# A change to a kernel

A Trainium2 kernel in raw Bass. Each change is traced through the code before it is run; then its result is given, and at the end why.

## The inputs

From the reference program:

~~~python
D_MODEL = 1024
BATCH = 1
SEQ = 256
DEPTH = 1
CHUNK = 64
LEFT_CHUNKS = 8
BAND = LEFT_CHUNKS + 1
N_HEADS = 16
HEAD_DIM = 64
D_ATTN = N_HEADS * HEAD_DIM
MAX_REL = 128
D_RNN = D_MODEL
N_RG_BLOCKS = 16
RG_BLOCK = D_RNN // N_RG_BLOCKS
CONV_W = 4
RG_C = 8.0
D_FF = ((8 * D_MODEL // 3 + 255) // 256) * 256
IN_COLS = 3 * D_ATTN + 2 * D_RNN + 2 * D_MODEL
EPS = 1e-6
NEG_INF = -1e30
DEPTH_2 = 2
N_MIXERS = 2
DN_HEADS = 8
DN_HEAD_DIM = 128
DN_DIM = DN_HEADS * DN_HEAD_DIM
DN_CONV = 4
DN_CHUNK = 64
DN_IN = 4 * DN_DIM + 2 * DN_HEADS
MB_HEADS = 8
MB_HEAD_DIM = D_MODEL // MB_HEADS
MB_DIM = MB_HEADS * MB_HEAD_DIM
MB_BLOCK = 256
MB_TOPK = 3
MB_QCHUNK = 16
D_FF_2 = 4 * D_MODEL
RMS_EPS = 1e-6
N_DN_LAYERS = (DEPTH_2 + 1) // 2
N_MB_LAYERS = DEPTH_2 // 2
_drawn_inputs = setup_inputs
def setup_inputs(seed=0):
    out = dict(first_inputs(seed))
    for name, value in second_inputs(seed + 1).items():
        if name != "x":
            out[name + "_2"] = value
    return out
def setup_inputs(seed=0):
    import zlib
    import numpy as np
    out = dict(_drawn_inputs(seed))
    spreads = {}
    factors = {'b_merge': 32.961,
     'conv_b': 2.708,
     'b_rg_r': 59.542,
     'b_rg_i': 39.567,
     'mix_norm_g_2': 2.701,
     'dn_out_norm_g_2': 5.394,
     'final_norm_g_2': 7.711,
     'mlp_norm_g_2': 8.0}
    for name, (base, spread) in spreads.items():
        noise = np.random.default_rng([zlib.crc32(name.encode()), seed]).standard_normal(out[name].shape)
        drawn = base * np.exp(spread * noise) if base else spread * noise
        out[name] = __import__('jax').numpy.asarray(drawn.astype(out[name].dtype))
    for name, factor in factors.items():
        out[name] = (out[name] * factor).astype(out[name].dtype)
    return out
~~~

## The kernel

This version passes the check below. Parts that the changes do not touch are left out, as marked.

~~~python
from contextlib import ExitStack
import concourse.bass as bass
from concourse import mybir
F32 = mybir.dt.float32
F32R = mybir.dt.float32r
ALU = mybir.AluOpType
ACT = mybir.ActivationFunctionType
AX_X = mybir.AxisListType.X
P = 128
D = 1024
TOK = 256
KB = D // P
TT = TOK // P
SLOTS = 3
CW = 2048
NCOL = CW // KB
# ... lines 17 to 21 left out
SEGMENTS = [
# ... lines 23 to 34 left out
NVEC = sum(n for _, n in VECTORS)
class Segment:
    def __init__(self, name, first, n):
        self.name, self.first, self.n = name, first, n
def plan():
    out, at = {}, 0
# ... lines 41 to 44 left out
class Step:
    def __init__(self, seg, j, i):
        self.seg, self.j, self.i = seg, j, i
        self.base = seg.first + j
        self.slot = self.base % SLOTS
    def _plus(self, n, per):
        return n if self.i is None else self.i * per + n
    @property
    def rel(self):
        return self._plus(self.j, SLOTS)
    def rel_at(self, off):
        return self._plus(self.j + off, SLOTS)
    def count(self, off=0):
        return self._plus(self.base + 1 + off, SLOTS)
    def local(self, off=0, per=1):
        return self._plus((self.j + 1) * per + off, SLOTS * per)
    def uses(self, ahead=0, per=1):
        return self._plus(((self.base + ahead) // SLOTS + 1) * per, per)
def steps(eng, seg, body, head=0, tail=0):
    for j in range(head):
        body(Step(seg, j, None))
    turns = (seg.n - head - tail) // SLOTS
    at = head
    if turns >= 2:
        with eng.Fori(0, turns, 1) as i:
            for j in range(SLOTS):
                body(Step(seg, head + j, i))
        at += turns * SLOTS
    for j in range(at, seg.n):
        body(Step(seg, j, None))
class Chain:
    def __init__(self, sem):
        self.sem, self.n = sem, 0
    def __call__(self, ins):
        self.n += 1
        ins.then_inc(self.sem, 1)
        return self.n
    def wait(self, eng, n=None):
        eng.wait_ge(self.sem, self.n if n is None else n)
def build(nc, a):
    seg = plan()
    K1 = 1024
    base = -(-nc.sbuf_base // 64) * 64
    def sb(name, shape, dt, kib):
        return nc.alloc_sbuf_tensor_at(name, shape, dt, offset=base + int(kib * K1) // 32 * 32)
    RC = sb("RC", [P, 4], F32, 111.3)
    SDC = sb("SDC", [P, 4], F32, 111.4)
    G23 = sb("G23", [P, KB], F32, 111.5)
    W2 = sb("W2", [P, KB, 2], F32, 111.6)
    Z = 111.75
    RAW = sb("RAW", [P, SLOTS, CW], F32, 0)
    WH = sb("WH", [P, SLOTS, CW], F32R, 24)
    WL = sb("WL", [P, SLOTS, CW], F32R, 48)
    H = sb("H", [P, KB, TOK], F32, 72)
    XHL = sb("XHL", [P, 2, KB, TOK], F32R, 80)
    XH, XL = XHL[:, 0], XHL[:, 1]
    XN = sb("XN", [P, KB, TOK], F32, 96)
    VEC = sb("VEC", [P, NVEC], F32, 104)
# ... lines 103 to 108 left out
    WBA = sb("WBA", [P, KB, 16], F32, 109)
    EPSC = sb("EPSC", [P, 1], F32, 109.5)
# ... lines 111 to 113 left out
    SUM = sb("SUM", [P, 4], F32, 109.9)
    RSUM = sb("RSUM", [P, 4], F32, 110)
    AROW = sb("AROW", [P, 8], F32, 110.1)
    DTB = sb("DTB", [P, 8], F32, 110.2)
# ... lines 118 to 126 left out
    BIAS = sb("BIAS", [P, 16, TOK], F32, Z + 24)
    OH = sb("OH", [P, KB, TOK], F32R, Z + 64.25)
    OL = sb("OL", [P, KB, TOK], F32R, Z + 72.25)
    XR = sb("XR", [P, KB, TOK + 3], F32, Z + 56)
# ... lines 131 to 173 left out
    ext_dram = nc.dram_tensor("bias_rows", [16, 384], F32, kind="Internal").ap()
    vec_at, at = {}, 0
    for name, n in VECTORS:
        vec_at[name] = at
        at += n
    def vec(name, j):
        return VEC[:, bass.ds(j + vec_at[name], 1)]
    with ExitStack() as ctx:
        PS = ctx.enter_context(nc.psum_tensor("PS", [P, 8, 512], F32))
        def sem(name):
# ... lines 184 to 189 stand in the diff
        freed = [sem(f"freed{s}") for s in range(SLOTS)]
        names = """rows_scaled vec_in wri_in kq_done tr_done on2 tab_in ext_ready ext_out bias_in row_in out_done const wri_zero
          bias_masked sq_done sq_added sum_done sd_done second_in rc_ready
          rows_ready rh_ready xh_ready xl_ready rows_done h4 h2 prep gab_done sg_in zs_done xout scored
          shifted exped scaled turned pt_ready pv_done oh_done ol_done conv_done rg_done gates_done th_done
          ea_done mu_ready rt_done ri_done scanned gl_done hs_ready yh_done y_done mix_ready mh_done ml_done
          dve pool sg_done hp_done hh_done hl_done tap0 tap1 tap2 tap3 tapped silu_done ba_done beta_done
# ... lines 197 to 203 stand in the diff
        def cols(w, c0, n=NCOL):
            return w.rearrange("(k p) n -> p k n", p=P)[:, :, bass.ds(c0, n)]
        def rows(w, r0):
            return w.rearrange("(k p) n -> p k n", p=P)[:, bass.ds(r0, KROWS), :]
        def source(name, rel):
            if name in ("xr", "qk", "v", "gr", "gab"):
                first = {"xr": 3072, "qk": 0, "v": 2048, "gr": 4096, "gab": 5120}[name]
                return cols(a["w_in"], rel * NCOL + first)
            if name == "dq" or name == "dz":
                return cols(a["dn_w_in"], rel * NCOL + (3072 if name == "dz" else 0))
            if name == "mv":
                return cols(a["mb_w_in"], rel * NCOL + 2048)
            if name == "mq":
                return cols(a["mb_w_in"], (rel % 2) * D + (rel // 2) * NCOL)
            if name in ("u0", "u1"):
                return cols(a["mlp_w_up"][int(name[1])], rel * NCOL)
            if name in ("w0", "w1"):
                return rows(a["mlp_w_down"][int(name[1])], rel * KROWS)
            if name == "fo":
                return rows(a["w_ffn_out"], rel * KROWS)
            w = {"fi": "w_ffn_in_pairs", "ao": "w_attn_out", "ro": "w_rnn_out", "wo": "w_o", "do": "dn_w_out", "mo": "mb_w_out"}
            return cols(a[w[name]], rel * NCOL)
        def fetch(eng, st):
            if st.i is not None or st.base >= SLOTS:
                eng.wait_ge(lo_done, st.count(-SLOTS))
            name = st.seg.name
# ... lines 230 to 235 stand in the diff
            return None if st.i is None and st.base + SLOTS - 1 >= TOTAL else SLOTS - 1
        def split_hi(act, st, ahead="next"):
            n = ahead_of(st) if ahead == "next" else ahead
            if n is None:
                return
            k = slot_of(st, n)
            act.wait_ge(raw_in[k], st.uses(n, 16))
            if st.i is not None or st.base + n >= SLOTS:
                act.wait_ge(mm_done, st.count(n - SLOTS))
            act.activation(WH[:, k], RAW[:, k], ACT.Copy).then_inc(hi_done, 1)
        def split_lo(dve, st, ahead="next"):
            n = ahead_of(st) if ahead == "next" else ahead
            if n is None:
                return
            k = slot_of(st, n)
            dve.wait_ge(hi_done, st.count(n))
            dve.tensor_tensor(WL[:, k], RAW[:, k], WH[:, k].bitcast(F32), ALU.subtract).then_inc(lo_done, 1)
        def product(pe, out, wh, wl, xh, xl, start, stop):
            pe.matmul(out, wh, xh, start=start, stop=False, skip_group_check=True)
            pe.matmul(out, wh, xl, start=False, stop=False, skip_group_check=True)
            return pe.matmul(out, wl, xh, start=False, stop=stop, skip_group_check=True)
        def bank_free(pe, st):
            if st.i is not None or st.base >= SLOTS:
                pe.wait_ge(freed[st.slot], st.uses(-SLOTS))
        def multiply(pe, st, xh, xl, pieces=None, tokens_out=False, between=None):
            pe.wait_ge(lo_done, st.count())
# ... lines 262 to 264 left out
            for b in range(2):
# ... lines 266 to 268 left out
                part = slice(b * P, b * P + P)
# ... lines 270 to 276 left out
            mm.then_inc(mm_done, 1)
# ... lines 278 to 283 left out
        def multiply_wide(pe, st, pieces=None, between=None):
            pe.wait_ge(lo_done, st.count())
# ... lines 286 to 288 left out
            for b in range(2):
# ... lines 290 to 292 left out
                part = slice(b * P, b * P + P)
# ... lines 294 to 300 left out
            mm.then_inc(mm_done, 1)
# ... lines 302 to 305 left out
        def multiply_rows(pe, st, ready):
            pe.wait_ge(lo_done, st.count())
            pe.wait_ge(s_.hl_done, ready)
            h = WH[:, st.slot].rearrange("p (k n) -> p k n", k=KROWS)
            l = WL[:, st.slot].rearrange("p (k n) -> p k n", k=KROWS)
            first = st.i is None and st.j == 0
# ... lines 312 to 315 left out
            for k, b in order:
                xh = HH[:, bass.ds(st.rel * KROWS + k, 1), :].rearrange("p k t -> p (k t)")
                xl = HL[:, bass.ds(st.rel * KROWS + k, 1), :].rearrange("p k t -> p (k t)")
                mm = product(pe, PS[:, b // 2, (b % 2) * TOK:(b % 2 + 1) * TOK],
                             h[:, k, b * P:(b + 1) * P], l[:, k, b * P:(b + 1) * P], xh, xl,
                             first and k == 0 and b % 2 == 0, last and k == KROWS - 1)
                if last and b % 2 and b < KB - 1 and k == KROWS - 1:
                    mm.then_inc(s_.rows_done, 1)
            mm.then_inc(mm_done, 1)
        def uses_upto(sg, k):
            return sum(1 for c in range(sg.first + sg.n) if c % SLOTS == k)
        def banks_free(pe, sg):
            for k in range(SLOTS):
# ... lines 329 to 336 stand in the diff
                return G23[:, j:j + 1]
            return vec(*[("norm_mix_g", j), ("norm_ffn_g", j), None, ("mlp_norm_g_2", j), ("mix_norm_g_2", 8 + j),
                         ("mlp_norm_g_2", 8 + j), ("final_norm_g_2", j)][m])
        def wait_h(eng, m, p):
            src = SOURCE[m]
            if src is None:
                eng.wait_ge(x_in[p], 16)
            elif src in h4_no:
                if p < SLOTS:
                    eng.wait_ge(freed[p], uses_upto(seg[src], p))
                else:
                    eng.wait_ge(s_.h4, h4_no[src])
            else:
                c = seg[src].first + p
                eng.wait_ge(freed[c % SLOTS], c // SLOTS + 1)
# ... lines 352 to 355 left out
        def squares(act, m, p):
            act.activation(XN[:, 2 * p:2 * p + 2], H[:, 2 * p:2 * p + 2], ACT.Square).then_inc(s_.sq_done, 1)
        def norm_high(act, m, p, squares=squares):
            wait_h(act, m, p)
            if m != FINAL:
                for j in (2 * p, 2 * p + 1):
                    ins = act.activation(XH[:, j], H[:, j], ACT.Copy, scale=weight(m, j))
# ... lines 363 to 365 left out
        def norm_low(dve, m, p):
# ... lines 367 to 370 left out
            ins.then_inc(s_.xl_ready, 1)
        def norm_add(pool, pc, m):
            pool.wait_ge(s_.sq_done, 4 * m + 2)
            pc(pool.tensor_tensor(XN[:, 0:2], XN[:, 0:2], XN[:, 2:4], ALU.add))
            pool.wait_ge(s_.sq_done, 4 * m + 4)
            pc(pool.tensor_tensor(XN[:, 4:6], XN[:, 4:6], XN[:, 6:8], ALU.add))
            pc.wait(pool)
            pc(pool.tensor_tensor(XN[:, 0:2], XN[:, 0:2], XN[:, 4:6], ALU.add))
            pc.wait(pool)
            pool.tensor_tensor(XN[:, 0], XN[:, 0], XN[:, 1], ALU.add).then_inc(s_.sq_added, 1)
        def norm_sums(pe, m):
            if m == FINAL:
                for j in range(KB):
                    if j % 2 == 0:
                        pe.wait_ge(s_.sq_done, 4 * m + j // 2 + 1)
                    mm = pe.matmul(PS[:, 4, 0:TOK], ONES[:], XN[:, j], start=(j == 0), stop=(j == KB - 1))
            elif m == 2:
                pe.wait_ge(s_.sq_done, 4 * m + 4)
# ... lines 389 to 392 left out
            else:
                pe.wait_ge(s_.sq_added, m + 1 - (m > 2))
# ... lines 395 to 397 left out
        def norm_root(act, m):
            act.wait_ge(s_.sum_done, m + 1)
            if m == 2:
                act.activation(SDC[:, 0:2], PS[:, 4, 0:4].rearrange("p (c x) -> p c x", x=2)[:, :, 0], ACT.Sqrt,
                               bias=EPSC[:], scale=1.0 / D).then_inc(s_.sd_done, 1)
                act.wait_ge(s_.second_in, 1)
                act.activation(SDC[:, 2:4], SDC[:, 2:4], ACT.Sqrt, bias=EPSC[:], scale=1.0 / D).then_inc(s_.sd_done, 1)
            elif m == FINAL:
                act.activation(RH[:], PS[:, 4, 0:TOK], ACT.Sqrt, bias=EPSC[:], scale=1.0 / D).then_inc(s_.sd_done, 1)
            else:
                act.activation(SDC[:, 0:2], PS[:, sums_bank(m), 0:2], ACT.Sqrt, bias=EPSC[:], scale=1.0 / D).then_inc(s_.sd_done, 1)
# ... lines 409 to 413 left out
        def norm_point(pe, m, at):
            if at == SUMS_AT[m]:
                norm_sums(pe, m)
            if at == ROWS_AT[m]:
                norm_rows(pe, m)
        def norm_scale(dve, ch, m):
            if m == 2:
                dve.wait_ge(s_.sd_done, 3)
                ch(dve.reciprocal(RC[:, 2:4], SDC[:, 0:2]))
                ch.wait(dve)
                ch(dve.tensor_tensor(SDC[:, 2:4], RC[:, 2:4], RC[:, 2:4], ALU.mult))
                ch.wait(dve)
# ... lines 426 to 429 left out
                ch.wait(dve)
# ... lines 431 to 438 left out
            ch.wait(dve)
            if m in (3, 5):
                ch(dve.tensor_tensor(RSTD[:], RSTD[:], RSTD[:], ALU.mult))
                ch.wait(dve)
        def by_rows(n):
            return RSTD[:, None, :].to_broadcast([P, n, TOK])
        def scale_rows(dve, sg, m):
            for b in range(4):
                if b < 3:
                    dve.wait_ge(s_.rows_done, 3 * h4_no[sg.name] - 2 + b)
                else:
                    dve.wait_ge(mm_done, sg.first + sg.n)
# ... lines 451 to 457 left out
        def add_rows(pool, sg):
            for b in range(4):
# ... lines 460 to 462 left out
                if b < SLOTS:
                    ins.then_inc(freed[b], sum(1 for c in range(sg.first, sg.first + sg.n) if c % SLOTS == b))
# ... lines 465 to 483 left out
        def attn_shift(dve, ch, n):
# ... lines 485 to 496 left out
            for e in range(2):
                for t, w in ((0, P), (1, TOK)):
                    ch.wait(dve, ch.n - 3)
                    ch(dve.tensor_reduce(out=NMX[:, 2 * e + t:2 * e + t + 1], in_=PR[:, e, P * t:P * t + w],
                                         axis=AX_X, op=ALU.max))
            ch.wait(dve)
            dve.tensor_scalar(NMX[:], NMX[:], -SCALE[True] if moba else -1.0, None, ALU.mult).then_inc(s_.shifted, 1)
        def attn_exp(act, n):
            act.wait_ge(s_.shifted, n + 1)
            for e in range(2):
                for t, w in ((0, P), (1, TOK)):
                    i = 2 * e + t
                    pr = PR[:, e, P * t:P * t + w]
                    act.activation(pr, pr, ACT.Exp, bias=NMX[:, i:i + 1], scale=SCALE[True] if n >= 8 else 1.0,
                                   accum_out=SUM[:, i:i + 1]).then_inc(s_.exped, 1)
        def attn_scale(dve, ch, n):
            dve.wait_ge(s_.exped, 4 * n + 4)
            ch(dve.reciprocal(RSUM[:], SUM[:]))
            ch.wait(dve)
# ... lines 516 to 529 left out
        def attn_pt(act, n):
            act.wait_ge(s_.turned, n + 1)
            for e in range(2):
                act.activation(turned_to(n)[:, e], PS[:, 5 + e, 0:384], ACT.Copy).then_inc(s_.pt_ready, 1)
        def attn_pv(pe, n):
# ... lines 535 to 539 left out
            for e, (_, _, _, vc, out) in enumerate(heads(n)):
                pt = turned_to(n)
                first, past, own = (queries(pt[:, e, P * b:P * b + P], n) for b in range(3))
# ... lines 543 to 546 left out
        def out_blocks(n):
            if n < 8:
                return slice(n, n + 1), PS[:, 7, 0:TOK].rearrange("p (c t) -> p c t", c=1)
            return slice(2 * (n - 8), 2 * (n - 8) + 2), PS[:, OUTB[n - 8], :].rearrange("p (c t) -> p c t", c=2)
        def attn_oh(act, n):
            act.wait_ge(s_.pv_done, n + 1)
            b, ps = out_blocks(n)
            act.activation(OH[:, b], ps, ACT.Copy).then_inc(s_.oh_done, 1)
        def attn_ol(dve, n):
            dve.wait_ge(s_.oh_done, n + 1)
            b, ps = out_blocks(n)
            dve.tensor_tensor(OL[:, b], ps, OH[:, b].bitcast(F32), ALU.subtract).then_inc(s_.ol_done, 1)
# ... lines 559 to 562 left out
            return Step(seg["mq"], t, None) if t < 8 else Step(seg["mv"], t - 8, None)
        def two(ap):
            return ap.rearrange("p (c t) -> p c t", c=2)
        def bank(st):
            return two(PS[:, st.slot, :])
        @block.sync
# ... lines 569 to 576 stand in the diff
            sp.wait_ge(s_.out_done, 64)
        @block.gpsimd
        def _(pool):
            pc = Chain(s_.pool)
            pc(pool.memset(ONES[:], 1.0))
            pool.memset(EPSC[:], EPS).then_inc(s_.const, 1)
            pc(pool.memset(WRI[:], 0.0))
            pool.memset(XR[:, :, 0:3], 0.0).then_inc(s_.wri_zero, 1)
            pc(pool.memset(IDENT[:], 0.0))
            pc.wait(pool)
            pool.affine_select(out=IDENT[:], in_=IDENT[:], compare_op=ALU.not_equal, fill=1.0, base=0,
                               pattern=[[-1, P]], channel_multiplier=1).then_inc(s_.const, 1)
# ... lines 589 to 602 stand in the diff
            pc(pool.tensor_copy(NALI[:], iot[:]))
            pc.wait(pool)
            pool.affine_select(out=NALI[:], in_=NALI[:], compare_op=ALU.is_ge, fill=NEG, base=P,
                               pattern=[[-1, TOK]], channel_multiplier=1).then_inc(s_.const, 1)
            for j in range(KB):
                if j % 2 == 0:
                    c = seg["xr"].first + j // 2
                    pool.wait_ge(freed[c % SLOTS], c // SLOTS + 1)
                pc(pool.tensor_scalar(XN[:, j], XR[:, j, 0:TOK], vec("conv_w", j), vec("conv_b", j), ALU.mult, ALU.add))
                for t in range(1, 4):
                    pc.wait(pool)
                    pc(pool.tensor_scalar(TAP[:, 0], XR[:, j, t:t + TOK], vec("conv_w", 8 * t + j), 1.0, ALU.mult, ALU.mult))
                    pc.wait(pool)
                    ins = pool.tensor_tensor(XN[:, j], XN[:, j], TAP[:, 0], ALU.add)
                    if t < 3:
                        pc(ins)
# ... lines 619 to 624 stand in the diff
            for j in range(KB):
                pool.wait_ge(s_.gates_done, 2 * j + 2)
                pc(pool.tensor_tensor(RI[:, j], RI[:, j], XN[:, j], ALU.mult))
            pc.wait(pool)
            for h in range(2):
                pool.wait_ge(s_.rt_done, h + 1)
                hb = slice(4 * h, 4 * h + 4)
                pool.tensor_tensor(RI[:, hb], RI[:, hb], MU[:, hb], ALU.mult).then_inc(s_.ri_done, 1)
            pool.wait_ge(s_.gl_done, 1)
            for p in range(4):
                pool.wait_ge(s_.scanned, 2 * p + 2)
                blk = slice(2 * p, 2 * p + 2)
                pool.tensor_tensor(XN[:, blk], XN[:, blk], GR[:, blk], ALU.mult).then_inc(s_.hs_ready, 1)
# ... lines 638 to 642 left out
            pc.wait(pool)
            pc(pool.affine_select(out=TRI[:], in_=TRI[:], compare_op=ALU.is_ge, fill=0.0, base=0,
                                  pattern=[[1, P]], channel_multiplier=-1))
            pc(pool.affine_select(out=NEGL[:], in_=NEGL[:], compare_op=ALU.is_gt, fill=NEG, base=0,
                                  pattern=[[-1, P]], channel_multiplier=1))
            pc(pool.affine_select(out=NEGU[:], in_=NEGU[:], compare_op=ALU.is_ge, fill=NEG, base=0,
                                  pattern=[[1, P]], channel_multiplier=-1))
            for l in range(7):
# ... lines 651 to 653 left out
                pc.wait(pool)
                pc(pool.affine_select(out=m[:, :, 0, :], in_=m[:, :, 0, :], compare_op=ALU.is_ge, fill=0.0, base=-w,
                                      pattern=[[-2 * w, P // (2 * w)], [0, w]], channel_multiplier=1))
                pc.wait(pool)
# ... lines 658 to 661 left out
            pool.wait_ge(mm_done, seg["fo"].first + seg["fo"].n)
            pc.wait(pool)
            pool.memset(UQ[:, :, 0:3], 0.0).then_inc(s_.uq_zero, 1)
            def last_tap(st):
# ... lines 666 to 670 left out
                pool.tensor_tensor(TAP2[:], UQ[:, bass.ds(st.rel_at(-1) * 2, 2), 3:TOK + 3], w, ALU.mult).then_inc(s_.tap3, 1)
                pool.wait_ge(s_.tap2, st.local(-2, 2))
                pool.wait_ge(s_.tap3, st.local(-1))
                pool.tensor_tensor(y, y, TAP2[:], ALU.add).then_inc(s_.tapped, 1)
            steps(pool, seg["dq"], lambda st: last_tap(st) if st.i is not None or st.j else None, head=3, tail=3)
            last_tap(Step(seg["dq"], seg["dq"].n, None))
            for g in range(4):
                am = AM[:, 4 * g:4 * g + 4]
                pool.wait_ge(s_.d_done, 2 * g + 1)
                pool.tensor_tensor(am, am, BETA[:, 4 * g:4 * g + 4, None].to_broadcast([P, 4, P]), ALU.mult).then_inc(s_.ab_done, 1)
            pool.wait_ge(s_.rh_ready, 1)
            pool.wait_ge(s_.xl_ready, 12)
            pool.wait_ge(s_.ba_done, 1)
            pc(pool.tensor_tensor(H[:], H[:], RH[:, None, :].to_broadcast([P, KB, TOK]), ALU.mult))
            pc.wait(pool)
            pool.tensor_tensor(H[:], H[:], VEC[:, fg:fg + KB, None].to_broadcast([P, KB, TOK]), ALU.mult).then_inc(s_.h2, 1)
            for l in range(7):
                for g in range(4):
# ... lines 689 to 696 left out
                    pool.tensor_tensor(CM[:, 4 * g:4 * g + 4], AM[:, 4 * g:4 * g + 4],
                                       LM[:, l, None, :].to_broadcast([P, 4, P]), ALU.mult).then_inc(s_.c_done, 1)
            pool.wait_ge(s_.zs_done, 4)
            pool.tensor_scalar(ZS[:], ZS[:], vec("dn_out_norm_g_2", 0), 1.0, ALU.mult, ALU.mult).then_inc(s_.zg_done, 1)
            norm_add(pool, pc, 3)
            add_rows(pool, seg["w0"])
            norm_add(pool, pc, 4)
            norm_add(pool, pc, 5)
            add_rows(pool, seg["w1"])
        def hidden_hi(act, st, width):
            k = slot_of(st, -1)
            act.activation(hid(HH, st, width), HP[:, k, 0:width * TOK].rearrange("p (c t) -> p c t", c=width),
                           ACT.Copy).then_inc(s_.hh_done, 1)
        def hid(t, st, width):
            return t[:, bass.ds(st.rel_at(-1) * width, width), :]
        def hidden_lo(dve, st, width, earlier):
            k = slot_of(st, -1)
            dve.wait_ge(s_.hh_done, st.local(earlier - 1))
            dve.tensor_tensor(hid(HL, st, width), HP[:, k, 0:width * TOK].rearrange("p (c t) -> p c t", c=width),
                              hid(HH, st, width).bitcast(F32), ALU.subtract).then_inc(s_.hl_done, 1)
        HBASE = {"fi": 0, "u0": 22, "u1": 38}
        def silu_ready(act, st):
            act.wait_ge(freed[slot_of(st, -1)], st.uses(-1))
        def squares_ready(earlier):
            def ready(act, st):
                act.wait_ge(s_.hp_done, st.local(earlier - 1))
            return ready
        @block.scalar
# ... lines 725 to 741 stand in the diff
                for e in range(2):
                    act.dma_start(WRI[64 * e:64 * e + 64, r, :, 64 * e:64 * e + 64],
# ... lines 744 to 751 stand in the diff
                act.wait_ge(s_.gates_done, 2 * j + 1)
                act.activation(RR[:, j], RR[:, j], ACT.Exp, scale=NSP8[:, j:j + 1]).then_inc(s_.ea_done, 1)
            def root(h):
                act.wait_ge(s_.mu_ready, h + 1)
                act.activation(MU[:, 4 * h:4 * h + 4], MU[:, 4 * h:4 * h + 4], ACT.Sqrt).then_inc(s_.rt_done, 1)
# ... lines 757 to 762 left out
            def merge_gate(c):
                st = Step(seg["gab"], c, None)
                act.wait_ge(freed[st.slot], st.uses())
                for j in (2 * c, 2 * c + 1):
                    ins = sigmoid(GAB[:, j], GAB[:, j], vec("b_merge", j))
# ... lines 768 to 777 stand in the diff
                split_hi(act, st)
                gate_pair(st.j)
            for st in (Step(seg["v"], j, None) for j in range(4)):
                split_hi(act, st)
                if st.j == 0:
                    for b in range(8):
# ... lines 784 to 787 left out
            for st in (Step(seg["gr"] if j < 4 else seg["gab"], j % 4, None) for j in range(8)):
                n = st.j if st.seg is seg["gr"] else st.j + 4
                split_hi(act, st)
# ... lines 791 to 794 left out
            for st in (Step(seg["gab"], j, None) for j in range(4, 8)):
                split_hi(act, st)
# ... lines 797 to 803 left out
            for p in range(4):
                act.wait_ge(s_.hs_ready, p + 1)
                act.activation(XH[:, 2 * p:2 * p + 2], XN[:, 2 * p:2 * p + 2], ACT.Copy).then_inc(s_.yh_done, 1)
            def mix_high(p):
                act.wait_ge(s_.mix_ready, p + 1)
                act.activation(OH[:, 2 * p:2 * p + 2], MIX[:, 2 * p:2 * p + 2], ACT.Copy).then_inc(s_.mh_done, 1)
# ... lines 810 to 843 left out
            act.wait_ge(s_.prep, 1)
# ... lines 845 to 853 left out
            def dq(st):
# ... lines 855 to 861 left out
                if st.i is None and st.j == 1:
# ... lines 863 to 868 left out
                    act.activation(AROW[:], AROW[:], ACT.Exp).then_inc(s_.sm_ready, 1)
# ... lines 870 to 877 left out
            for st in (Step(seg["dz"], j, None) for j in range(4)):
# ... lines 879 to 885 left out
                if st.j == 1:
                    act.activation(XN[:], QKV[:, 0:8], ACT.Square).then_inc(s_.l2sq, 1)
# ... lines 888 to 895 left out
            for u in range(2):
                act.wait_ge(s_.l2sum, u + 1)
                act.activation(RNS[:, 16 * u:16 * u + 16], PS[:, 4 + u, 0:16], ACT.Sqrt, bias=EPSC[:]).then_inc(s_.l2sd, 1)
# ... lines 899 to 903 left out
            def copy_x(n):
                g = n % 4
                act.wait_ge(s_.x_done, n + 1)
                act.activation(TX[:, 4 * g:4 * g + 4], PS[:, 2 + n % 2, :].rearrange("p (n i) -> p n i", n=4), ACT.Copy).then_inc(s_.x_out, 1)
            for n in range(24):
                g = n % 4
                act.wait_ge(s_.p1_done, n + 1)
                act.activation(P1[:, 4 * g:4 * g + 4], PS[:, n % 2, :].rearrange("p (n i) -> p n i", n=4), ACT.Copy).then_inc(s_.p1_out, 1)
                if 2 <= n < 22:
                    copy_x(n - 2)
            for g in range(2):
                act.wait_ge(s_.w_done, g + 1)
                act.activation(NW[:, 4 * g:4 * g + 4], PS[:, g, :].rearrange("p (n i) -> p n i", n=4), ACT.Copy, scale=-1.0).then_inc(s_.w_out, 1)
# ... lines 917 to 920 left out
            act.activation(RNS[:, 0:16], PS[:, 4, 0:16], ACT.Sqrt, bias=EPSC[:], scale=1.0 / P).then_inc(s_.osd, 1)
            for u in range(4):
                act.wait_ge(s_.on2, u + 1)
                act.activation(DOH[:, 2 * u:2 * u + 2], OD[:, 2 * u:2 * u + 2], ACT.Copy).then_inc(s_.oo, 1)
            residual("do", 3)
            def mlp(layer):
                sq = squares_ready(16 * layer)
                def up(st):
# ... lines 929 to 934 left out
                    act.wait_ge(mm_done, st.count())
                    act.activation(two(SG[:, st.slot]), wide_sides(st)[1], ACT.Copy).then_inc(s_.low_out, 1)
# ... lines 937 to 959 left out
        def _(dve):
            ch = Chain(s_.dve)
            def softplus(n, ready):
                v = [SMALL[:, i, 0:n] for i in range(6)]
                ch.wait(dve)
                dve.scalar_tensor_tensor(out=v[1], in0=v[0], scalar=-1.0, in1=v[0], op0=ALU.mult, op1=ALU.max).then_inc(s_.ey_done, 1)
                dve.wait_ge(s_.sm_ready, ready)
                ch(dve.tensor_scalar(v[2], v[1], 2.0, None, ALU.add))
                ch.wait(dve)
                ch(dve.reciprocal(v[2], v[2]))
                ch.wait(dve)
                ch(dve.tensor_tensor(v[2], v[2], v[1], ALU.mult))
                ch.wait(dve)
                ch(dve.tensor_tensor(v[3], v[2], v[2], ALU.mult))
                ch.wait(dve)
                ch(dve.tensor_scalar(v[4], v[3], 1.0 / 17, None, ALU.mult))
                for k in range(7, 0, -1):
                    ch.wait(dve)
                    ch(dve.scalar_tensor_tensor(out=v[4], in0=v[4], scalar=1.0 / (2 * k + 1), in1=v[3], op0=ALU.add, op1=ALU.mult))
                ch.wait(dve)
                ch(dve.scalar_tensor_tensor(out=v[4], in0=v[4], scalar=1.0, in1=v[2], op0=ALU.add, op1=ALU.mult))
                ch(dve.tensor_scalar(v[5], v[0], 0.0, None, ALU.max))
                ch.wait(dve)
                ch(dve.scalar_tensor_tensor(out=v[5], in0=v[4], scalar=2.0, in1=v[5], op0=ALU.mult, op1=ALU.add))
                ch.wait(dve)
                return v[5]
            def read_out(st, out, by=None):
# ... lines 987 to 997 stand in the diff
                dve.wait_ge(s_.th_done, 4 * h + 4)
                ch(dve.tensor_tensor(MU[:, hb], RR[:, hb], RR[:, hb], ALU.mult))
                ch.wait(dve)
                dve.scalar_tensor_tensor(out=MU[:, hb], in0=MU[:, hb], scalar=1.0, in1=TH[:, hb], op0=ALU.add,
                                         op1=ALU.mult).then_inc(s_.mu_ready, 1)
            def scan(h):
                dve.wait_ge(s_.ri_done, h + 1)
                for b in range(4 * h, 4 * h + 4):
                    dve.tensor_tensor_scan(XN[:, b], RR[:, b], RI[:, b], 0.0, ALU.mult, ALU.add).then_inc(s_.scanned, 1)
            def tiles(ap):
                return ap.rearrange("p c (b t) -> p c b t", b=TT)
            def read_v(st):
                read_out(st, VT[:, :, bass.ds(st.rel * NCOL, NCOL)], RC[:, 0:2, None].to_broadcast([P, TT, NCOL]))
# ... lines 1011 to 1018 stand in the diff
                    ch(dve.tensor_scalar(SMALL[:, 0, 0:8], VEC[:, lam:lam + 8], -1.0, None, ALU.mult))
                    sp = softplus(8, 1)
                    ch(dve.tensor_scalar(SP8[:], sp, 8.0, None, ALU.mult))
                    ch(dve.tensor_scalar(NSP8[:], sp, -8.0, None, ALU.mult))
            for st in (Step(seg["qk"], j, None) for j in range(8)):
                split_lo(dve, st)
                dve.wait_ge(mm_done, st.count())
# ... lines 1026 to 1030 left out
            for st in (Step(seg["v"], j, None) for j in range(4)):
                split_lo(dve, st)
# ... lines 1033 to 1039 left out
            for st in (Step(seg["gr"] if j < 4 else seg["gab"], j % 4, None) for j in range(8)):
                n = st.j if st.seg is seg["gr"] else st.j + 4
                attn_shift(dve, ch, n)
                split_lo(dve, st)
# ... lines 1044 to 1054 left out
            for st in (Step(seg["ao"], j, None) for j in range(4)):
                j = st.j
                split_lo(dve, st)
                dve.wait_ge(mm_done, st.count())
                dve.wait_ge(s_.gab_done, 8)
                dve.tensor_tensor(MIX[:, 2 * j:2 * j + 2], bank(st), GAB[:, 2 * j:2 * j + 2], ALU.mult).then_inc(freed[st.slot], 1)
            for p in range(4):
                blk = slice(2 * p, 2 * p + 2)
                dve.wait_ge(s_.yh_done, p + 1)
                dve.tensor_tensor(XL[:, blk], XN[:, blk], XH[:, blk].bitcast(F32), ALU.subtract).then_inc(s_.y_done, 1)
            def mix_lo(p):
                blk = slice(2 * p, 2 * p + 2)
                dve.wait_ge(s_.mh_done, p + 1)
                dve.tensor_tensor(OL[:, blk], MIX[:, blk], OH[:, blk].bitcast(F32), ALU.subtract).then_inc(s_.ml_done, 1)
            for st in (Step(seg["ro"], j, None) for j in range(4)):
# ... lines 1070 to 1073 left out
                dve.wait_ge(mm_done, st.count())
                dve.tensor_tensor(MU[:, blk], bank(st), GAB[:, 8 + 2 * st.j:10 + 2 * st.j], ALU.mult).then_inc(freed[st.slot], 1)
                dve.wait_ge(freed[st.slot], st.base // SLOTS + 1)
                dve.tensor_tensor(MIX[:, blk], MIX[:, blk], MU[:, blk], ALU.add).then_inc(s_.mix_ready, 1)
            mix_lo(3)
            def residual(name, m):
                for st in (Step(seg[name], j, None) for j in range(4)):
# ... lines 1081 to 1084 left out
                    dve.wait_ge(mm_done, st.count())
                    dve.tensor_tensor(hb, hb, bank(st), ALU.add).then_inc(freed[st.slot], 1)
# ... lines 1087 to 1092 left out
            def up(st):
# ... lines 1094 to 1098 left out
                dve.wait_ge(mm_done, st.count())
# ... lines 1100 to 1108 left out
            def taps(st):
                for t in range(2):
                    for b in range(2):
# ... lines 1112 to 1117 left out
                        dve.scalar_tensor_tensor(out=y, in0=UQ[:, bass.ds(blk, 1), t + 1:t + 1 + TOK],
                                                 scalar=vec("dn_conv_w_2", blk + 24 * (t + 1)), in1=y,
                                                 op0=ALU.mult, op1=ALU.add).then_inc((s_.tap1, s_.tap2)[t], 1)
            def per_head(t):
                return t[:, :, None].to_broadcast([P, 4, P])
            def dq(st):
# ... lines 1124 to 1126 left out
                if st.i is None and st.j == 1:
# ... lines 1128 to 1131 left out
                    sp = softplus(16, 3)
                    ch(dve.tensor_tensor(GT[:].rearrange("p (c h) -> p c h", c=TT), sp.rearrange("p (c h) -> p c h", c=TT),
                                         AROW[:, None, :].to_broadcast([P, TT, 8]), ALU.mult))
                    ch.wait(dve)
# ... lines 1136 to 1141 left out
                if st.i is None and st.j == 0:
                    dve.wait_ge(s_.uq_zero, 1)
# ... lines 1144 to 1150 left out
            def exponents(g):
# ... lines 1152 to 1154 left out
                dve.tensor_tensor(AT[:, r], NEGU[:, None, :].to_broadcast([P, 4, P]), four(6 + g % 2), ALU.add).then_inc(s_.b_read, 1)
                ch.wait(dve, ch.n)
                dve.tensor_tensor(AM[:, r], AM[:, r], per_head(GC[:, r]), ALU.add).then_inc(s_.dt_ready, 1)
                dve.wait_ge(s_.b_read, g + 1)
                dve.tensor_tensor(AT[:, r], AT[:, r], per_head(GC[:, r]), ALU.subtract).then_inc(s_.dt_ready, 1)
            steps(dve, seg["dq"], dq, head=3, tail=3)
            for st in (Step(seg["dz"], j, None) for j in range(4)):
# ... lines 1162 to 1164 left out
                dve.wait_ge(mm_done, st.count())
# ... lines 1166 to 1184 left out
            def attention(g):
                r = slice(4 * g, 4 * g + 4)
                dve.wait_ge(s_.d_done, 2 * g + 2)
                if g < 2:
                    ch(dve.tensor_copy(LAST[:, r], AT[:, r, P - 1:P].rearrange("p n i -> p (n i)")))
                    ch.wait(dve)
# ... lines 1191 to 1195 left out
            for g in range(4):
# ... lines 1197 to 1200 left out
                dve.tensor_tensor(TX[:, r], ident4, CM[:, r], ALU.subtract).then_inc(s_.tx_in, 1)
                dve.wait_ge(s_.ct_done, g + 1)
                dve.tensor_tensor(TY[:, r], ident4, four(UB[g]), ALU.subtract).then_inc(s_.ty_out, 1)
            for n in range(24):
                r = slice(4 * (n % 4), 4 * (n % 4) + 4)
                dve.wait_ge(s_.q_done, n + 1)
                dve.tensor_tensor(TY[:, r], TY[:, r], four(4 + n % 2), ALU.subtract).then_inc(s_.ty_out, 1)
# ... lines 1208 to 1229 left out
            for u in range(4):
                blk = slice(2 * u, 2 * u + 2)
                dve.wait_ge(s_.osq, u + 1)
                dve.tensor_tensor(OD[:, blk], OD[:, blk], ZS[:, blk], ALU.mult).then_inc(s_.gated, 1)
            dve.wait_ge(s_.osd, 1)
            dve.reciprocal(RNC[:, 0:16], RNS[:, 0:16]).then_inc(s_.rnc, 1)
            for u in range(4):
                blk = slice(2 * u, 2 * u + 2)
                dve.wait_ge(s_.gated, u + 1)
                dve.wait_ge(s_.orows, u + 1)
                dve.tensor_tensor(OD[:, blk], OD[:, blk], two(PS[:, RB[u], :]), ALU.mult).then_inc(s_.on2, 1)
            for u in range(4):
                blk = slice(2 * u, 2 * u + 2)
                dve.wait_ge(s_.oo, u + 1)
                dve.tensor_tensor(DOL[:, blk], OD[:, blk], DOH[:, blk].bitcast(F32), ALU.subtract).then_inc(s_.yy, 1)
            dve.wait_ge(s_.h2, 1)
            residual("do", 3)
            def mlp(layer):
                def square(st):
# ... lines 1249 to 1251 left out
                    dve.wait_ge(s_.low_out, st.local(16 * layer))
                    dve.tensor_tensor(two(SG[:, st.slot]), two(SG[:, st.slot]), wide_sides(st)[0], ALU.add).then_inc(freed[st.slot], 1)
# ... lines 1254 to 1286 left out
            ch.wait(dve)
            for p in range(4):
                for j in (2 * p, 2 * p + 1):
                    ins = dve.scalar_tensor_tensor(out=XN[:, j], in0=H[:, j], scalar=weight(FINAL, j), in1=RSTD[:],
# ... lines 1291 to 1293 left out
        def _(pe):
            def times_x(m, tokens_out=False):
                def body(st):
                    if st.i is not None:
                        return multiply(pe, st, XH, XL, None, tokens_out)
                    multiply(pe, st, XH, XL, None if st.j else (s_.xl_ready, 4 * m), tokens_out,
                             between=lambda: norm_point(pe, m, 2 * st.j))
                    norm_point(pe, m, 2 * st.j + 1)
                return body
            def times_x_wide(m):
                def body(st):
                    if st.i is not None:
                        return multiply_wide(pe, st)
                    multiply_wide(pe, st, None if st.j else (s_.xl_ready, 4 * m),
                                  between=lambda: norm_point(pe, m, 2 * st.j))
# ... lines 1309 to 1317 stand in the diff
                multiply(pe, st, XH, XL)
                pe.wait_ge(s_.conv_done, j + 1)
                if j >= 2:
                    pe.wait_ge(s_.gates_done, 2 * j - 2)
                for r in range(2):
                    mm = pe.matmul(PS[:, 3 + j % 2, r * TOK:(r + 1) * TOK], WRI[:, r, j], XN[:, j], start=True, stop=True)
                mm.then_inc(s_.rg_done, 1)
            steps(pe, seg["v"], lambda st: multiply(pe, st, XH, XL, tokens_out=True))
            c = seg["gr"].first - 1
# ... lines 1327 to 1329 left out
            for st in (Step(seg["gr"] if j < 4 else seg["gab"], j % 4, None) for j in range(8)):
                n = st.j if st.seg is seg["gr"] else st.j + 4
                multiply(pe, st, XH, XL)
# ... lines 1333 to 1337 left out
            for st in (Step(seg["gab"], j, None) for j in range(4, 8)):
                multiply(pe, st, XH, XL)
# ... lines 1340 to 1517 left out
            for u in range(4):
# ... lines 1519 to 1522 left out
                mm.then_inc(s_.orows, 1)
# ... lines 1524 to 1530 left out
            pe.wait_ge(s_.const, 3)
# ... lines 1532 to 1583 left out
~~~

## The check

Each version is built for the chip and then run in the instruction-level simulator with its race detector on. The run must end, and the outputs must be finite and agree with the reference within bounds. A version can fail by a data race, a semaphore race, a deadlock, NaN or inf, wrong values, a read of memory that it has not written, or a refusal by the build. The simulator fills memory that was never written with NaN and refuses most reads of bytes that still belong to an earlier tile. The race detector takes semaphore waits and drains, with what follows from them, as order. Queue order serves between TensorE's matmuls and transposes, except in the row-tile case below; on another engine it does not order a compute instruction's write after an earlier compute instruction's read, whatever the distance. It also counts as data races, when nothing orders them, two engines on one PSUM bank and 32-partition quadrant, reads included; two matmuls from different row tiles of one tiling mode into one bank and quadrant; and two Pool instructions in which different Q7 cores both read or both write the same 16 partitions, the cores being counted from each operand's start partition. A wait on an engine's compute instruction covers its earlier compute instructions. Most reads of SBUF or PSUM bytes last written under another tensor's name are refused, padding included.

## Change 1, to the kernel above

~~~diff
--- before.py
+++ after.py
@@ -184,6 +184,7 @@
             return ctx.enter_context(nc.semaphore(name))
         raw_in = [sem(f"raw_in{s}") for s in range(SLOTS)]
         x_in = [sem(f"x_in{p}") for p in range(4)]
+        piece_in = [sem(f"piece_in{p}") for p in range(6)]
         hi_done = sem("hi_done")
         lo_done = sem("lo_done")
         mm_done = sem("mm_done")
@@ -197,7 +198,7 @@
           ey_done g_ready gc_sum gc_done sm_ready l2sq l2sum l2sd rnc unit_rows l2done b_done b_read dt_ready
           d_done ab_done gk_done a_done at_done ct_done vt_out c_done p1_done p1_out q_done x_done x_out
           tx_in ty_out zg_done vn0 vn0_out s_done s_out w_done w_out vn1 vn1_out o_done o_out osq osum osd
-          orows gated uq_zero yy oo low_out""".split()
+          orows gated uq_zero yy oo low_out hi_piece lo_piece""".split()
         s = {n: sem(n) for n in names}
         s_ = type("Sems", (), s)
         block = ctx.enter_context(nc.Block())
@@ -230,6 +231,40 @@
             k = KROWS if name in ("fo", "w0", "w1") else KB
             dst = RAW[:, st.slot, :].rearrange("p (k n) -> p k n", k=k)
             eng.dma_start(dst, source(name, st.rel)).then_inc(raw_in[st.slot], 16)
+        def piece_of(c, p):
+            return (slice(None), c, slice(512 * p, 512 * p + 512))
+        def piece_landed(c, p):
+            return piece_in[3 * c + p] if p < 3 else raw_in[c]
+        def fetch_piece(eng, c, p):
+            dst = RAW[piece_of(c, p)].rearrange("p (k n) -> p k n", k=2)
+            eng.dma_start(dst, source("xr", c)[:, 2 * p:2 * p + 2, :]).then_inc(piece_landed(c, p), 16)
+        def split_hi_piece(act, c, p):
+            act.wait_ge(piece_landed(c, p), 16)
+            act.activation(WH[piece_of(c, p)], RAW[piece_of(c, p)], ACT.Copy).then_inc(s_.hi_piece if p < 3 else hi_done, 1)
+        def split_lo_piece(dve, c, p):
+            if p < 3:
+                dve.wait_ge(s_.hi_piece, 3 * c + p + 1)
+            else:
+                dve.wait_ge(hi_done, c + 1)
+            dve.tensor_tensor(WL[piece_of(c, p)], RAW[piece_of(c, p)], WH[piece_of(c, p)].bitcast(F32),
+                              ALU.subtract).then_inc(s_.lo_piece if p < 3 else lo_done, 1)
+        def multiply_pieces(pe, st):
+            c = st.base
+            h = WH[:, c].rearrange("p (k n) -> p k n", k=KB)
+            l = WL[:, c].rearrange("p (k n) -> p k n", k=KB)
+            for p in range(4):
+                if c == 0:
+                    pe.wait_ge(s_.xl_ready, p + 1)
+                if p < 3:
+                    pe.wait_ge(s_.lo_piece, 3 * c + p + 1)
+                else:
+                    pe.wait_ge(lo_done, c + 1)
+                for b in range(2):
+                    part = slice(b * P, b * P + P)
+                    for k in (2 * p, 2 * p + 1):
+                        mm = product(pe, PS[:, c, b * TOK:(b + 1) * TOK], h[:, k, part], l[:, k, part], XH[:, k], XL[:, k],
+                                     k == 0 and b == 0, k == KB - 1)
+            mm.then_inc(mm_done, 1)
         def slot_of(st, ahead):
             return (st.base + ahead) % SLOTS
         def ahead_of(st):
@@ -329,8 +364,8 @@
                 pe.wait_ge(freed[k], uses_upto(sg, k) - sum(1 for c in range(sg.first, sg.first + sg.n) if c % SLOTS == k))
         SOURCE = [None, "wo", "fo", "do", "w0", "mo", "w1"]
         FINAL = 6
-        SUMS_AT = [2, 1, 1, 2, 2, 2]
-        ROWS_AT = [3, 2, 2, 5, 3, 5]
+        SUMS_AT = [3, 1, 1, 2, 2, 2]
+        ROWS_AT = [4, 2, 2, 5, 3, 5]
         h4_no = {"fo": 1, "w0": 2, "w1": 3}
         def weight(m, j):
             if m == 2:
@@ -569,8 +604,13 @@
         def _(sp):
             for p in range(4):
                 sp.dma_start(H[:, 2 * p:2 * p + 2], a["x"].rearrange("(j p) t -> p j t", p=P)[:, 2 * p:2 * p + 2]).then_inc(x_in[p], 16)
-            for name, n in SEGMENTS:
-                steps(sp, seg[name], lambda st: fetch(sp, st), head=SLOTS if name == "xr" else 0)
+                fetch_piece(sp, 0, p)
+            for p in range(4):
+                fetch_piece(sp, 1, p)
+            for j in range(2, seg["xr"].n):
+                fetch(sp, Step(seg["xr"], j, None))
+            for name, n in SEGMENTS[1:]:
+                steps(sp, seg[name], lambda st: fetch(sp, st))
             for p in range(4):
                 sp.wait_ge(s_.xout, p + 1)
                 sp.dma_start(a["out"].rearrange("(j p) t -> p j t", p=P)[:, 2 * p:2 * p + 2], XN[:, 2 * p:2 * p + 2]).then_inc(s_.out_done, 16)
@@ -589,14 +629,6 @@
             pool.wait_ge(s_.tab_in, 16)
             pool.tensor_copy(EXT[:, 0:127], EXT[:, 127:128].to_broadcast([16, 127])).then_inc(s_.ext_ready, 1)
             pool.wait_ge(s_.vec_in, 16)
-            pool.wait_ge(s_.row_in, 48)
-            fg, g3 = vec_at["final_norm_g"], vec_at["mix_norm_g_2"]
-            pc(pool.memset(W2[:, :, 0:1], 1.0))
-            pc(pool.tensor_tensor(W2[:, :, 1], VEC[:, fg:fg + KB], VEC[:, fg:fg + KB], ALU.mult))
-            pc(pool.tensor_tensor(G23[:], VEC[:, fg:fg + KB], VEC[:, g3:g3 + KB], ALU.mult))
-            pc.wait(pool)
-            pool.tensor_tensor(WBA[:], WBA[:], G23[:, :, None].to_broadcast([P, KB, 16]), ALU.mult).then_inc(s_.prep, 1)
-            norm_add(pool, pc, 0)
             iot = nc.alloc_sbuf_tensor_at("IOT", [P, TOK], mybir.dt.int32, offset=base + int((Z + 89) * K1))
             pc(pool.iota(iot[:], pattern=[[1, TOK]], base=-P, channel_multiplier=-1))
             pc.wait(pool)
@@ -619,6 +651,14 @@
                     else:
                         ins.then_inc(s_.conv_done, 1)
                         pool.wait_ge(s_.conv_done, j + 1)
+            pool.wait_ge(s_.row_in, 48)
+            fg, g3 = vec_at["final_norm_g"], vec_at["mix_norm_g_2"]
+            pc(pool.memset(W2[:, :, 0:1], 1.0))
+            pc(pool.tensor_tensor(W2[:, :, 1], VEC[:, fg:fg + KB], VEC[:, fg:fg + KB], ALU.mult))
+            pc(pool.tensor_tensor(G23[:], VEC[:, fg:fg + KB], VEC[:, g3:g3 + KB], ALU.mult))
+            pc.wait(pool)
+            pool.tensor_tensor(WBA[:], WBA[:], G23[:, :, None].to_broadcast([P, KB, 16]), ALU.mult).then_inc(s_.prep, 1)
+            pool.wait_ge(s_.prep, 1)
             pool.wait_ge(s_.bias_in, 16)
             pool.memset(BIAS[64:P, :, 192:TOK], NEG).then_inc(s_.bias_masked, 1)
             pool.wait_ge(s_.bias_masked, 1)
@@ -725,17 +765,18 @@
         def _(act):
             act.dma_start(VEC[:], a["vectors"]).then_inc(s_.vec_in, 16)
             act.dma_start(EXT[:, 127:384], a["rel_reversed"]).then_inc(s_.tab_in, 16)
-            act.dma_start(AROW[:], a["dn_a_log"].partition_broadcast(P)).then_inc(s_.row_in, 16)
-            act.dma_start(DTB[:], a["dn_dt_bias"].partition_broadcast(P)).then_inc(s_.row_in, 16)
-            act.dma_start(WBA[:], cols(a["dn_w_in"], 4096, 16)).then_inc(s_.row_in, 16)
+            act.wait_ge(s_.const, 1)
+            act.activation(SUM[:, 0:1], EPSC[:], ACT.Copy)
             act.wait_ge(s_.vec_in, 16)
-            first = Step(seg["xr"], 0, None)
             for p in range(4):
                 norm_high(act, 0, p, squares=False)
-            split_hi(act, first, 0)
+                split_hi_piece(act, 0, p)
+            squares(act, 0, 0)
+            squares(act, 0, 1)
             for p in range(4):
-                squares(act, 0, p)
-            split_hi(act, first, 1)
+                split_hi_piece(act, 1, p)
+            squares(act, 0, 2)
+            squares(act, 0, 3)
             act.wait_ge(s_.wri_zero, 1)
             act.wait_ge(s_.pool, 2)
             for r, w in enumerate(("w_rg_r", "w_rg_i")):
@@ -744,8 +785,12 @@
                                   a[w].rearrange("(j e) d f -> e d j f", e=2)[e]).then_inc(s_.wri_in, 16)
             act.wait_ge(s_.ext_ready, 1)
             act.dma_start(ext_dram, EXT[:]).then_inc(s_.ext_out, 16)
-            act.wait_ge(s_.ext_out, 16)
-            act.dma_start(BIAS[:], bass.AP(tensor=ext_dram.tensor, offset=0, ap=[[1, P], [384, 16], [1, TOK]])).then_inc(s_.bias_in, 16)
+            def late_inputs():
+                act.wait_ge(s_.ext_out, 16)
+                act.dma_start(BIAS[:], bass.AP(tensor=ext_dram.tensor, offset=0, ap=[[1, P], [384, 16], [1, TOK]])).then_inc(s_.bias_in, 16)
+                act.dma_start(AROW[:], a["dn_a_log"].partition_broadcast(P)).then_inc(s_.row_in, 16)
+                act.dma_start(DTB[:], a["dn_dt_bias"].partition_broadcast(P)).then_inc(s_.row_in, 16)
+                act.dma_start(WBA[:], cols(a["dn_w_in"], 4096, 16)).then_inc(s_.row_in, 16)
             def sigmoid(out, ps, bias):
                 return act.activation(out, ps, ACT.Sigmoid, bias=bias)
             def decay(j):
@@ -768,10 +813,10 @@
                 ins.then_inc(s_.gab_done, 1)
             for st in (Step(seg["xr"], j, None) for j in range(4)):
                 split_hi(act, st)
-                if st.j == 0:
-                    act.wait_ge(s_.const, 1)
+                if st.j == 1:
                     norm_root(act, 0)
                 if st.j == 2:
+                    late_inputs()
                     act.wait_ge(s_.ey_done, 1)
                     act.activation(SMALL[:, 1, 0:8], SMALL[:, 1, 0:8], ACT.Exp, scale=-1.0).then_inc(s_.sm_ready, 1)
             for st in (Step(seg["qk"], j, None) for j in range(8)):
@@ -987,11 +1032,17 @@
                 dve.wait_ge(mm_done, st.count())
                 dve.tensor_tensor(out, bank(st), by_rows(2) if by is None else by, ALU.mult).then_inc(freed[st.slot], 1)
             dve.wait_ge(s_.vec_in, 16)
-            first = Step(seg["xr"], 0, None)
             for p in range(4):
                 norm_low(dve, 0, p)
-            split_lo(dve, first, 0)
-            split_lo(dve, first, 1)
+                split_lo_piece(dve, 0, p)
+            for p in range(4):
+                split_lo_piece(dve, 1, p)
+            dve.wait_ge(s_.sq_done, 4)
+            ch(dve.tensor_tensor(XN[:, 0:4], XN[:, 0:4], XN[:, 4:8], ALU.add))
+            ch.wait(dve)
+            ch(dve.tensor_tensor(XN[:, 0:2], XN[:, 0:2], XN[:, 2:4], ALU.add))
+            ch.wait(dve)
+            dve.tensor_tensor(XN[:, 0], XN[:, 0], XN[:, 1], ALU.add).then_inc(s_.sq_added, 1)
             def one_less_square(h):
                 hb = slice(4 * h, 4 * h + 4)
                 dve.wait_ge(s_.ea_done, 4 * h + 4)
@@ -1011,8 +1062,11 @@
             for st in (Step(seg["xr"], j, None) for j in range(4)):
                 split_lo(dve, st)
                 if st.j == 0:
+                    continue
+                if st.j == 1:
                     norm_scale(dve, ch, 0)
                     dve.wait_ge(s_.wri_zero, 1)
+                    read_out(Step(seg["xr"], 0, None), XR[:, 0:2, 3:TOK + 3])
                 read_out(st, XR[:, 2 * st.j:2 * st.j + 2, 3:TOK + 3])
                 if st.j == 1:
                     lam = vec_at["rg_lambda"]
@@ -1309,9 +1363,12 @@
                     norm_point(pe, m, 2 * st.j + 1)
                 return body
             for st in (Step(seg["xr"], j, None) for j in range(4)):
-                if st.j == 1:
+                if st.j < 2:
+                    multiply_pieces(pe, st)
                     pe.wait_ge(s_.const, 2)
-                times_x(0)(st)
+                    norm_point(pe, 0, 2 * st.j + 1)
+                else:
+                    times_x(0)(st)
             pe.wait_ge(s_.wri_in, 64)
             for st in (Step(seg["qk"], j, None) for j in range(8)):
                 j = st.j
~~~

### Trace

1. The hunks, in order.
   - Semaphores: `piece_in[0..5]`, `hi_piece`, `lo_piece`.
   - Helpers: `piece_of`, `fetch_piece`, `split_hi_piece`, `split_lo_piece`, `multiply_pieces` over RAW, WH, WL slots 0 and 1 and PS banks 0 and 1.
   - `SUMS_AT[0]` 2 to 3, `ROWS_AT[0]` 3 to 4.
   - SP: x blocks interleaved with pieces of chunk 0, then pieces of chunk 1, then `fetch` for xr 2 onwards, then `SEGMENTS[1:]`.
   - Pool: W2, G23, WBA preparation moved behind the convolution; `norm_add(pool, pc, 0)` removed.
   - ACT: AROW, DTB, WBA and BIAS DMAs moved to `late_inputs`; a Copy of EPSC into SUM[:, 0:1]; piece splits mixed with squares; `norm_root(act, 0)` at xr step 1.
   - DVE: piece splits, the sum of squares on XN, xr step 0 read out at step 1.
   - PE: steps 0 and 1 by pieces.

2. Piece shapes. Piece p of slot c is columns 512p..512p+511, and NCOL = 2048/8 = 256, so it holds k = 2p and 2p+1. The source `[:, 2 * p:2 * p + 2, :]` is [128, 2, 256], and the destination rearranged with k=2 is the same. Pieces 0 to 3 fill 2048 columns exactly. ACT and DVE get [128, 512] SBUF operands with the dtypes of `split_hi` and `split_lo`. Legal.

3. Piece counts. Pieces 0..2 of chunk c use `piece_in[3 * c + p]`, indices 0..5, one DMA each, waited at 16. Piece 3 gives `raw_in[c]` its 16, so the later `st.uses(n, 16)` for chunk 3 is still 32. `hi_piece` runs 1,2,3 then 4,5,6, waited at 3c+p+1; `hi_done` becomes 1 and 2 at p = 3; `lo_piece` and `lo_done` mirror that. Chunk 2 then yields `hi_done` 3, which `split_lo` at step 0 waits for through `st.count(2)` = 3. Each of these counters has one incrementing engine, or one DMA per value.

4. Does the refill of slot 0 overtake a piece? Chunk 3's `fetch` waits `lo_done` ≥ 1. That increment is DVE's fourth piece; a wait on it covers the earlier three, and each followed ACT's read of that piece. Chunk 4 waits `lo_done` ≥ 2 likewise. WH slot 0 is rewritten after `mm_done` ≥ 1, and WL slot 0 after `hi_done` 4, which follows from it.

5. Matmul pieces. For c = 0, PE waits `xl_ready` p+1, one increment per pair, then `lo_piece` or `lo_done`. For c = 1 the x waits already stand earlier on PE. Start is `k == 0 and b == 0`. Does b = 1 then add to stale data? The Trainium skill's PSUM page says first_mm clears the bits of the whole 2 KiB bank in the quadrants written; b = 1, k = 0 comes later, on columns 256..511, finds its bits clear and overwrites. No later start occurs in that bank, so pieces 1..3 accumulate. Arguments match `product`, and outputs match `bank(st)`. The last product carries `mm_done`.

6. Norm points. Step 0 calls `norm_point(pe, 0, 1)`: nothing. Step 1 calls 3: the sums. Step 2's `between` calls 4: the rows. Each fires once. ONES and IDENT are covered by `const` ≥ 2.

7. Is there a cycle? PE sums need `sq_added` ≥ 1, from DVE after its eight pieces and `sq_done` ≥ 4; ACT issues all four squares before the xr loop with waits on loads and on its own data only. ACT step 0 splits chunk 2 with no PE wait. ACT step 1 splits chunk 3 on `mm_done` ≥ 1, then `norm_root` on `sum_done` 1. DVE step 0 gives `lo_done` 3 and continues; step 1 splits chunk 3 on `hi_done` 4, then `norm_scale`. PE step 2 needs only `lo_done` 3, then stands in the middle for the norm, which depends on PE step 1. PE step 3 needs `freed[0]` ≥ 1, from the deferred read-out at DVE step 1. ACT step 2 needs `mm_done` ≥ 2 and chunk 4, which needs `lo_done` 2; then `ey_done`, which DVE reaches after both read-outs. DVE's wait for `sm_ready` is answered there. No cycle in the printed lines; the bodies of `norm_rows` and part of `norm_scale` are left out.

8. Deferred read-out. `read_out(Step(seg["xr"], 0, None), ...)` waits `mm_done` ≥ 1, reads bank 0, and increments `freed[0]`. Meanwhile PE is in bank 2 or waits for `freed[0]`. The zero columns of XR are ordered by `wri_zero` and are disjoint from columns 3 onwards. RSTD is ready after the closing `ch.wait`.

9. XN. ACT writes the squares; DVE's `sq_done` 4 covers all. The three adds have `ch.wait` between them, and in-place operands coincide element for element: 8 blocks to 4, 2, 1. PE reads XN[:, 0]. Pool's convolution formerly followed its own norm_add and PE; now it overwrites XN with only `freed[0]` ≥ 1 in front. Does that order it after PE's read? `sum_done` to ACT, `sd_done` to DVE, then DVE's read-out increments `freed[0]`. The chain holds, and it covers DVE's own adds too.

10. Does `sq_added` with two producers race? DVE gives 1. Later increments come from pool's `norm_add`, which waits for later `sq_done` values, produced by ACT after `norm_root(act, 0)`, itself after PE's wait for 1. A later wait cannot be met without DVE's increment, which is already ordered. It closes.

11. Removed pool work. `pc.wait` uses the chain's own count, so fewer increments do not matter; ACT's literal `s_.pool` ≥ 2 still means ONES and WRI. `fg` and `g3` are still assigned before the later use of `fg`. VEC is covered by `vec_in`. W2's columns 0 and 1 are distinct bytes, and `pc.wait` precedes G23's use.

12. Who reads G23, W2 and WBA before `prep`? ACT has `act.wait_ge(s_.prep, 1)` late, ahead of the second stage; the sums of m = 2 wait for `sq_done` 12. The exact place of that norm in lines 845 to 853 is left out, but the wait is still there. For pool, `row_in` 48 comes from `late_inputs` at ACT step 2, which needs nothing that pool gives after `ext_ready`, itself given before the convolution. So pool's convolution and ACT do not block each other.

13. BIAS: the DMA still follows `ext_out` 16 in ACT's queue, and pool still masks after `bias_in`. The DRAM rows are ordered.

14. SUM copy: EPSC is written before `const` 1; [128, 1] fp32 in SBUF is legal. The later `accum_out` write to SUM[:, 0] follows `shifted`, from DVE after its waits on ACT's `hi_done`, which cover this Copy. ACT's bias EPSC in `norm_root` is covered by the same early wait.

15. Semaphores: the name list now has 123, plus 19 in arrays, about 142; the Trainium skill gives 256 per core. `SEGMENTS[1:]` supposes xr is first; the list is left out, but slot 0 for xr was already used with literal steps and `head=SLOTS`.

16. Weighing. No printed line breaks an order or a count. The riskiest access is pool's convolution write to XN after norm_add left its queue; `pool.wait_ge(freed[c % SLOTS], c // SLOTS + 1)` closes it through the read-out. Residual risk lies in left-out parts of the norm and in possible literal counts elsewhere. The forecast is a pass.

Verdict before the run: it passes the check (chance of passing: 83 in 100).

### Result

The version passed the check. It also gave the right result on a Trainium2 chip.

## Why change 1 passed

A near version failed with a data race:

~~~text
RaceCondition: Serialization hazard (Pool instruction with Q7 core 4 writing SBUF partitions 64-79 then Pool instruction with Q7 core 0 writing SBUF partitions 64-79): the earlier instruction is Pool instruction #75 and engine Pool is only synchronized with Pool instructions through #74 when the current instruction issues; two Q7 cores both reading, or both writing, the same 16 SBUF partitions at the same time can corrupt data and hang the Pool engine (seen on trn2 hardware). Make the Pool engine wait for the earlier instruction's completion before it issues the current one.
Earlier instruction:
[cut]
~~~

From that version to this one:

~~~diff
--- before.py
+++ after.py
@@ -659,4 +659,5 @@
             pc.wait(pool)
             pool.tensor_tensor(WBA[:], WBA[:], G23[:, :, None].to_broadcast([P, KB, 16]), ALU.mult).then_inc(s_.prep, 1)
+            pool.wait_ge(s_.prep, 1)
             pool.wait_ge(s_.bias_in, 16)
             pool.memset(BIAS[64:P, :, 192:TOK], NEG).then_inc(s_.bias_masked, 1)
~~~

The easiest break is where the moved Pool block meets the BIAS mask. The `WBA` multiply starts at partition 0, so core 4 writes partitions 64-79. `BIAS[64:P, :, 192:TOK]` starts at 64, so core 0 writes the same partitions. The deciding rule comes from the check and the message: two cores must not both write the same 16 partitions unordered. The Trainium skill's GPSIMD page adds that consecutive Pool instructions are no barrier between cores.

`pool.wait_ge(s_.bias_in, 16)` does not help: `bias_in` comes from an ACT DMA that depends on nothing the multiply produces. Only the multiply's own `then_inc(s_.prep, 1)` followed by `pool.wait_ge(s_.prep, 1)` orders the pair.

The near version lacks exactly that wait. Its message names core 4, then core 0, both writing 64-79, and Pool synchronized only through #74. Instruction #75 is likely the multiply and the later one likely the memset. The synchronization through #74 fits the `pc.wait(pool)` in front of the multiply.

In the kernel before the change the block stood ahead of the convolution, whose last `pool.wait_ge(s_.conv_done, j + 1)` covered every earlier Pool instruction before the mask.

The trace in hindsight. The forecast was right. Steps 7 and 9 carried it: no cycle, and the convolution's writes to XN ordered through `freed[0]`. One clause of step 7 is false: ahead of the squares ACT waits not only on loads and its own data but also on Pool, in `act.wait_ge(s_.const, 1)`. Pool gives that count from its first memsets, which wait for nothing, so no cycle follows. Step 15's total stands, 123 names plus 19, so 142, but only 16 of the 19 are in arrays: `hi_done`, `lo_done` and `mm_done` are single semaphores.

The gap is an omission: steps 11 to 13 examined the moved Pool block and the mask without comparing Q7 cores or using the added `pool.wait_ge(s_.prep, 1)`, the line the near version shows to be needed. In front of the mask, step 13 names only `bias_in`.

Steps 7, 8 and 9 leaned on left-out lines of the norm, and step 15 on the left-out segment list. The pass, on simulator and chip, settles those doubts for this version.

To carry over. When a Pool instruction is moved next to one whose operand starts at another partition, compare which Q7 cores write the same 16 partitions, and look between them for a wait that covers the earlier instruction's completion (its own increment or a later Pool compute instruction's), or an explicit drain.
